# A change to a kernel

A Trainium2 kernel in raw Bass. Each change is traced through the code before it is run; then its result is given, and at the end why.

## The inputs

From the reference program:

~~~python
D_MODEL = 1024
BATCH = 1
SEQ = 128
DEPTH = 2
DEC_BATCH = 1
DEC_SEQ = 512
PAST_LEN = 128
GRID_W = 64
N_EVEN = (DEPTH + 1) // 2
N_ODD = DEPTH // 2
D_MIX = D_MODEL
D_A = D_MIX // 2
H_A = 4
DH_A = D_A // H_A
CHUNK = 128
D_RG = D_MIX // 2
H_RG = 8
BLK_RG = D_RG // H_RG
CONV_W = 4
RG_C = 8.0
HEAD_DIM = 64
N_HEADS = D_MIX // HEAD_DIM
N_KV = 4
GQA = N_HEADS // N_KV
WINDOW = 128
QBLK = 128
ROPE_BASE = 10000.0
D_FF = 4 * D_MODEL
N_MOD = 6
EPS = 1e-6
NEG_INF = -1e30
kernel_name = 'hybrid_dit_gmlp_rglru_swa_step'
~~~

The reference program's inputs, by name, type and shape:

~~~text
x_prompt: float32 [1, 128, 1024]
x_sample: float32 [1, 512, 1024]
c: float32 [1, 1024]
state_rglru: float32 [1, 1, 2, 512]
cache_k: float32 [1, 1, 128, 4, 64]
cache_v: float32 [1, 1, 128, 4, 64]
c_ctx: float32 [1024]
w_mod: float32 [2, 1024, 6144]
b_mod: float32 [2, 6144]
norm_mix_pre: float32 [2, 1024]
norm_mix_post: float32 [2, 1024]
norm_ffn_pre: float32 [2, 1024]
norm_ffn_post: float32 [2, 1024]
w_ffn_in: float32 [2, 1024, 4096]
w_ffn_out: float32 [2, 4096, 1024]
w_in_even: float32 [1, 1024, 2048]
w_out_even: float32 [1, 1024, 1024]
gmlp_norm: float32 [1, 512]
gmlp_ws: float32 [1, 4, 128, 128]
gmlp_bs: float32 [1, 4, 128]
rg_conv_w: float32 [1, 2, 4, 512]
rg_conv_b: float32 [1, 2, 512]
rg_wa: float32 [1, 2, 8, 64, 64]
rg_ba: float32 [1, 2, 512]
rg_wi: float32 [1, 2, 8, 64, 64]
rg_bi: float32 [1, 2, 512]
rg_lambda: float32 [1, 2, 512]
w_qkv: float32 [1, 1024, 1536]
w_out_odd: float32 [1, 1024, 1024]
attn_sink: float32 [1, 16]
~~~

## The kernel

This version passes the check below. Parts that the changes do not touch are left out, as marked.

~~~python
from contextlib import ExitStack
import numpy as np
import concourse.bass as bass
from concourse import mybir
P = 128
D = 1024
KD = D // P
TT = 5
TOK = TT * P
LAT = 4
FF = 4 * D
FC = FF // 512
HD = 64
NKV = 4
N_MOD = 6
RAWN = 2
RING = 6
AS = 6
EPS = 1e-6
AWAY = {(0, 4, 1, 0): "h_first", (0, 4, 1, 1): "h_second", (1, 4, 0, 0): "y_first", (1, 4, 0, 1): "gates",
        (1, 4, 1, 1): "y_second"}
AWAY.update({(layer, c, half, kh): ("ff_first", "ff_second")[kh] for layer, c in ((0, 5), (1, 0), (1, 1), (1, 3), (1, 5))
             for half in (0, 1) for kh in (0, 1)})
HALF = TOK // 2
PAIRS = FF // 256
UNITS = 2 * RING
FFN_BLOCKS = 1 + (2 * 8 + (PAIRS - 2) * 11) // 2
G_MIX, G_FFN, CW, CB, BA, BI, LAM, ST, BS, NCOL = 0, 16, 32, 64, 72, 80, 88, 96, 104, 108
def schedule():
    loads, steps = [], []
    n = dict(block=0, a=0, b=0, m=0)
    def load(kind, **spec):
        blocks = 2 if kind in ("acols", "bcols") else 0
        if kind == "mod":
            spec["away"] = AWAY.get((spec["layer"], spec["c"], spec["half"], spec["kh"]))
        loads.append(dict(kind=kind, first=n["block"], blocks=blocks, m=n["m"], **spec))
        n["block"] += blocks
        return len(loads) - 1
    def step(kind, uses_a=0, uses_b=0, uses_m=0, frees=0, **spec):
        s = dict(kind=kind, a=n["a"], b=n["b"], m=n["m"], split=[], **spec)
        n["a"] += uses_a
        n["b"] += uses_b
        n["m"] += uses_m
        if frees:
            done = n.setdefault("freed", 0)
            s["split"] = list(range(done + RING, done + RING + frees))
            n["freed"] = done + frees
        s["frees"] = frees
        steps.append(s)
        return s
    pend = []
    def flush():
        if pend:
            kind, layer, c, half, k = pend.pop()
            step(kind, uses_m=1, layer=layer, c=c, half=half, n=k)
    cb, nread, nvec = [0], [0], [0]
    def mod_load(layer, c, half):
        ld = load("mod", layer=layer, c=c, half=half, kh=0, n=nread[0], vec=None)
        load("mod", layer=layer, c=c, half=half, kh=1, n=nread[0], vec=None)
        return ld
    def mod(layer, c, half, ld=None):
        flush()
        if ld is None:
            ld = mod_load(layer, c, half)
        step("mod", uses_m=1, layer=layer, c=c, half=half, ld=ld, n=cb[0])
        pend.append(("modfin", layer, c, half, cb[0]))
        cb[0] += 1
        nread[0] += 1
    def apair(what, tile, src, col, ld=None, kh=0):
        if ld is None:
            ld = load("acols", src=src, col=col)
        step("A", uses_a=2, frees=2, what=what, tile=tile, j=loads[ld]["first"], kh=kh)
    def bgroup(what, nb, t, j, ph=None):
        step("B", uses_b=1, frees=4 if t == TT - 1 else 0, what=what, nb=nb, t=t, j=j, ph=ph)
    def bhalf(src, nb, kh):
        return loads[load("bcols", src=src, col=512 * nb, kh=kh)]["first"]
    def bload(src, nb):
        j = bhalf(src, nb, 0)
        bhalf(src, nb, 1)
        return j
    tcount = [0]
    def P_(ph, t, parts=("post", "pre")):
        for part in parts:
            if (part == "post" and ph) or (part == "pre" and ph < 4):
                step(part, ph=ph, t=t, yb=n["b"] - 1)
                if part == "pre" and ph != 2 and (t < TT - 1 or not ph):
                    step("norm", ph=ph, t=t)
    def T_(ph, t, cut=True, groups=False):
        step("T", uses_m=0 if groups else 2, uses_b=2 if groups else 0, ph=ph, t=t, tm=n["m"], tb=n["b"] if groups else None, n=tcount[0])
        if cut:
            cut_()
    def turn_(ph, t):
        of = next(s for s in reversed(steps) if s["kind"] == "T" and s["t"] == t)
        step("turn", ph=ph, t=t, tm=of["tm"], tb=of["tb"])
    def cut_(t=None):
        of = next(s for s in reversed(steps) if s["kind"] == "T" and t in (None, s["t"]))
        step("cut", ph=of["ph"], t=of["t"], tm=of["tm"], tb=of["tb"], n=tcount[0])
        tcount[0] += 1 - of["ph"] % 2
    def normed(ph, t):
        behind = 3 if ph == 2 else 2
        early = ph == 2 and t == TT - 1
        if t >= behind:
            T_(ph, t - behind, cut=early)
            if ph % 2 and t < TT - 1:
                turn_(ph, t - behind)
        P_(ph, t, ("post",))
        if ph % 2 and t == TT - 1:
            turn_(ph, t - behind)
        elif t >= behind and not early:
            cut_()
        P_(ph, t, ("pre",))
        if ph == 2 and t:
            step("norm", ph=ph, t=t - 1)
    def gate_out(layer, c, half):
        step("gout", q=gate_no(layer, c, half))
    def gate_in(layer, c, half):
        step("gin", q=gate_no(layer, c, half), layer=layer, c=c, half=half)
    funits, nproduct = [], [0]
    def ffn(layer, fillers, ahead=None):
        fill = list(fillers)
        ph = 1 if layer == 0 else 3
        first_unit, done = 2 * n["block"], len(funits)
        n["block"] += FFN_BLOCKS
        last_out = [i for i, s in enumerate(steps) if s["kind"] == "B" and s["what"] == "wout" and s["ph"] == ph]
        w1_ld, w2_ld = {}, {}
        def w1_load(p):
            w1_ld[p] = load("w1s", layer=layer, p=p)
        def w2_load(p):
            w2_ld[p] = load("w2s", layer=layer, p=p)
        events = []
        def product(p, name):
            step("P", layer=layer, p=p, name=name, count=nproduct[0])
            nproduct[0] += 1
            events.append(len(steps) - 1)
        def group(p, q):
            step("g", uses_b=1, layer=layer, p=p, nh=q // TT, t=q % TT, by_dve=q < 3)
            events.append(len(steps) - 1)
        def direct(p, f, part):
            step("N", layer=layer, p=p, f=f, part=part)
            events.append(len(steps) - 1)
        w1_load(0)
        w1_load(1)
        w2_load(0)
        asked = fill[0] + (mod_load(*fill.pop(0)),)
        step("norm", ph=ph, t=TT - 1)
        last_norm = len(steps) - 1
        direct(0, 0, 0)
        T_(ph, TT - 2, cut=False, groups=True)
        turn_(ph, TT - 2)
        fourth_turn = len(steps) - 1
        cut_(TT - 3)
        direct(0, 1, 0)
        T_(ph, TT - 1, cut=False, groups=True)
        turn_(ph, TT - 1)
        cut_(TT - 2)
        cut_(TT - 1)
        direct(1, 0, 0)
        direct(1, 1, 0)
        step("comb", layer=layer, c=0)
        step("nsq", layer=layer)
        step("comb", layer=layer, c=1, rest=[(p, (f, 0)) for p in (0, 1) for f in (0, 1)])
        direct(0, 0, 1)
        step("comb", layer=layer, c=2)
        direct(0, 1, 1)
        w1_load(2)
        direct(1, 0, 1)
        direct(1, 1, 1)
        mod(*asked)
        step("comb1", layer=layer)
        for q in range(2 * TT):
            group(0, q)
            if q == 6:
                step("t1_low", layer=layer)
            if q == 7:
                flush()
        for p in range(1, PAIRS - 2):
            asked = fill[0] + (mod_load(*fill.pop(0)),) if fill else None
            w2_load(p)
            w1_load(p + 2)
            q = 0
            for name, ngroups in (("P1", 0), ("P6", 0), ("P2", 0), ("P5", 0), ("P7", 1), ("P4", 1), ("P3", 8)):
                product(p + 1, name)
                for _ in range(ngroups):
                    group(p, q)
                    q += 1
                    if q == 3 and asked:
                        mod(*asked)
                    elif q == 7:
                        flush()
            if p in (1, 2):
                if p == 2:
                    gate_in(layer, 5, 0)
                gate_out(layer, 5, p - 1)
            elif p == 3:
                gate_in(layer, 5, 1)
        w2_load(PAIRS - 2)
        w2_load(PAIRS - 1)
        assert not fill and not pend
        first = bhalf(*ahead, 0) if ahead else None
        for name in ("P1", "P6", "P2", "P5", "P7", "P4", "P3"):
            product(PAIRS - 1, name)
        for t in range(TT):
            step("G2", uses_b=2, layer=layer, t=t, ph=ph + 1)
            events.append(len(steps) - 1)
            if t == 2 and ahead:
                steps[-1]["split"] = [first, first + 1]
            if t == TT - 1 and ahead:
                steps[-1]["split"] = list(range(first + 2, first + RING))
            if ph + 1 < 4:
                normed(ph + 1, t)
            else:
                P_(ph + 1, t)
        n["freed"] = n["block"] - (2 if ahead else 0)
        order = [(p, name) for p in (0, 1) for name in ("A11", "A12", "A21", "A22")] + [(0, kt, nh) for nh in (0, 1) for kt in (0, 1)]
        for p in range(2, PAIRS):
            order += [(p, name) for name in (("A11", "A12", "S2", "S1", "A22", "S4", "S3") if p > 2 else
                                             ("A11", "A12", "A22", "S2", "S1", "S3", "S4"))]
            if p < PAIRS - 1:
                order += [(p - 1, kt, nh) for nh in (0, 1) for kt in (0, 1)]
        order += [(p, kt, nh) for nh in (0, 1) for p in (PAIRS - 2, PAIRS - 1) for kt in (0, 1)]
        assert len(order) == 2 * FFN_BLOCKS - 2
        used, first_use = {}, {}
        def uses(o, e):
            used[o] = e
            first_use.setdefault(o, e)
        for e, i in enumerate(events):
            s = steps[i]
            if s["kind"] == "P":
                uses((s["p"], OPERANDS[s["name"]][0]), e)
            elif s["kind"] == "N":
                for k in ("1", "2"):
                    uses((s["p"], f"A{s['f'] + 1}{k}"), e)
            elif s["kind"] == "g":
                for kt in (0, 1):
                    uses((s["p"], kt, s["nh"]), e)
            else:
                for p in (PAIRS - 2, PAIRS - 1):
                    for kt in (0, 1):
                        for nh in (0, 1):
                            uses((p, kt, nh), e)
        def holder(k):
            return k - UNITS + (2 if k < 2 * UNITS - 2 else 0)
        place, before = {}, -3
        ring_order = [("w1", 0), ("w1", 1)] + [x for p in range(PAIRS - 2) for x in (("w2", p), ("w1", p + 2))] + \
            [("w2", PAIRS - 2), ("w2", PAIRS - 1)]
        of_load = lambda o: ("w1", o[0]) if len(o) == 2 else ("w2", o[0])
        NS = 8
        for k, o in enumerate(order):
            if k < 8:
                at = (-3, -2, -1, -0.5)[k // 2]
            elif k == 8:
                at = 4
            else:
                at = before if before < NS and (k < 2 or place[order[k - 2]] < before) else before + 1
                if k >= UNITS:
                    at = max(at, used[order[holder(k)]])
                r = ring_order.index(of_load(o))
                if r > 1:
                    freed = max(place[x] for x in place if of_load(x) == ring_order[r - 2])
                    at = max(at, freed + (4 if freed < NS else 6))
                if o[-1] in ("S4", "S3"):
                    cycle = NS + 2 * TT + 17 * (o[0] - 3)
                    at = max(at, cycle + 9 if o[0] > 2 else NS + 5)
                if o == (2, "S2"):
                    at = max(at, NS + 4)
                if o == (2, "S1"):
                    at = before
                if o[-1] in ("S2", "S3", "S4"):
                    at = max(at, place[o[0], {"S2": "A11", "S3": "A22", "S4": "A12"}[o[1]]] + 2)
            place[o] = before = min(at, len(events) - TT)
            assert place[o] < first_use[o], (o, place[o], first_use[o])
        index = lambda e: events[e] if e >= 0 else {-3: last_out[7], -2: last_out[8], -1: last_norm, -0.5: fourth_turn}[e]
        for k, o in enumerate(order):
            u = dict(layer=layer, slot=(first_unit + k + (2 if k >= UNITS else 0)) % UNITS, number=done + k, ld=w1_ld[o[0]] if len(o) == 2 else w2_ld[o[0]], of=o)
            if k >= UNITS:
                u["after"] = steps[events[used[order[holder(k)]]]]
            else:
                u["after"] = steps[last_out[TT - 1 if k < 4 else -1]]
            funits.append(u)
            steps[index(place[o])].setdefault("cast", []).append(u)
            if o[-1] in ("S2", "S3", "S4"):
                steps[index(place[o] - 1)].setdefault("add", []).append(u)
            if o[-1] == "S2":
                steps[index(place[o] - 2)].setdefault("add", []).append(dict(layer=layer, ld=u["ld"], of=(o[0], "S1")))
        by_name = {(u["layer"], *u["of"]): u for u in funits}
        for e, i in enumerate(events):
            s = steps[i]
            if s["kind"] == "P":
                s["unit"] = by_name[layer, s["p"], OPERANDS[s["name"]][0]]
                if s["name"] in OUTPUT:
                    late = {"P4": 1, "P3": 0}.get(s["name"], 2) if s["p"] == PAIRS - 1 else 2
                    steps[events[e + late]].setdefault("rest", []).append((s["p"], s["name"]))
            elif s["kind"] == "N":
                s["units"] = [by_name[layer, s["p"], f"A{s['f'] + 1}{k}"] for k in (1, 2)]
                if s["part"]:
                    steps[events[e + (1 if s["p"] == 0 else 9)]].setdefault("rest", []).append((s["p"], (s["f"], s["part"])))
            elif s["kind"] == "g":
                s["units"] = [by_name[layer, s["p"], kt, s["nh"]] for kt in (0, 1)]
            else:
                s["units"] = [[by_name[layer, p, kt, nh] for p in (PAIRS - 2, PAIRS - 1) for kt in (0, 1)] for nh in (0, 1)]
        return first
    for t in range(TT):
        P_(0, t)
    for t in range(3):
        step("xt", t=t)
    step("sheet", uses_m=1)
    mod(0, 0, 0)
    scale_ld = mod_load(0, 1, 0)
    ld = load("acols", src=("w_in",), col=1536)
    for t in range(3, TT):
        step("xt", t=t)
    steps[-1]["split"] = [0, 1]
    mod(0, 1, 0, scale_ld)
    flush()
    for f in range(4):
        step("h0", f=f)
    mod(0, 0, 1)
    step("A0", i=0, j=0)
    mod(0, 1, 1)
    flush()
    step("A0", i=1, j=0)
    for f in range(4, KD):
        step("h0", f=f)
    steps[-1]["split"] = [2, 3, 4, 5]
    apair("xr", 0, ("w_in",), 1536, ld, kh=1)
    step("lambda")
    apair("xr", 2, ("w_in",), 1536 + 256)
    def rg(tile, d):
        step("rg", uses_a=2, tile=tile, d=d)
    def root(tile):
        step("root", tile=tile)
    fill = [(0, 2, 0), (0, 2, 1), (0, 3, 0), (0, 3, 1)]
    after = {("v", 0): [(rg, 0, 0)], ("v", 1): [(rg, 0, 1), (mod, *fill[0])], ("v", 2): [(root, 0)], ("v", 4): [(rg, 1, 0)],
             ("u", 0): [(mod, *fill[1]), (rg, 1, 1), (step, "vroot")], ("u", 1): [(root, 1)], ("u", 2): [(rg, 2, 0), (mod, *fill[2])],
             ("u", 3): [(rg, 2, 1)], ("u", 4): [(root, 2)]}
    for what, nb in (("v", 1), ("u", 0)):
        j = bload(("w_in",), nb)
        for t in range(TT):
            bgroup(what, nb, t, j)
            if (what, t) == ("v", 0):
                step("wst", uses_m=1)
            for act_, *spec in after.get((what, t), []):
                act_(*spec)
            if (what, t) == ("u", 1):
                step("vnorm")
    ld = load("acols", src=("w_in",), col=1024)
    ld2 = load("acols", src=("w_in",), col=1024 + 256)
    j_out = bload(("w_out_even",), 0)
    apair("gate", 0, ("w_in",), 1024, ld)
    step("yb", tile=0, of=steps[-1]["a"])
    for d in (0, 1):
        rg(3, d)
    step("gmlp", uses_a=4)
    gate_out(0, 2, 0)
    gate_out(0, 2, 1)
    step("ybh", tile=0)
    flush()
    for t in (0, 1):
        step("ya", uses_m=1, t=t)
    apair("gate", 2, ("w_in",), 1024 + 256, ld2)
    gated = steps[-1]["a"]
    root(3)
    step("ybl", tile=0)
    step("yb", tile=2, of=gated)
    step("ybh", tile=2)
    gate_in(0, 2, 0)
    gate_in(0, 2, 1)
    step("ybl", tile=2)
    mod(*fill[3])
    for nb in (0, 1):
        j = bload(("w_out_even",), nb) if nb else j_out
        for t in range(TT):
            bgroup("wout", nb, t, j, ph=1)
            if nb == 0 and t + 2 < TT:
                step("ya", uses_m=1, t=t + 2)
            if nb == 0 and t in (1, 3):
                mod(0, 4, t // 2)
            if nb == 0 and t in (0, 4):
                flush()
            if nb:
                normed(1, t)
    j_kv = ffn(0, [(0, 5, 0), (0, 5, 1), (1, 0, 0), (1, 0, 1), (1, 1, 0), (1, 1, 1), (1, 3, 0), (1, 3, 1)], (("w_qkv",), 2))
    bhalf(("w_qkv",), 2, 1)
    j_first = bhalf(("w_qkv",), 0, 0)
    step("l1in")
    units = [(g, t) for t in range(TT) for g in range(NKV)]
    last = len(units) - 1
    def unit(kind, i, **uses):
        step(kind, n=i, g=units[i][0], t=units[i][1], **uses)
    def turn(i, kts):
        step("TR", uses_m=1 if i < NKV else 0, n=i, g=units[i][0], t=units[i][1],
             kts=[kt for kt in kts if kt < len(key_tiles(units[i][1]))])
    def around(i):
        unit("S", i, heads=(0, 1))
        unit("max", i, heads=(0, 1))
        if i:
            unit("sums", i - 1)
        if 2 < i <= 2 + NKV:
            unit("PV", i - 3, uses_m=1)
        if i > 1 + NKV:
            turn(i - 2, (0, 1))
        if i > 2 + NKV:
            unit("rest", i - 3)
        unit("S", i, heads=(2, 3))
        unit("exps", i, heads=(0, 1))
        if i < last:
            unit("Q", i + 1, uses_m=1)
        asked = n["m"] - 1
        unit("max", i, heads=(2,))
        if 2 < i <= 2 + NKV:
            unit("rest", i - 3)
        if i > 1:
            turn(i - 2, (2, 3) if i > 1 + NKV else (0,))
        if i < last:
            unit("queries", i + 1, u=asked)
        unit("max", i, heads=(3,))
        unit("exps", i, heads=(2, 3))
        if i > 1 + NKV:
            unit("PV", i - 2, uses_m=1)
    k_read = {}
    def keys_turned(t, group=None):
        k_read[t] = n["m"]
        step("kT", uses_m=1, t=t, group=group)
    for nb in (2, 0, 1):
        j = j_kv if nb == 2 else j_first if nb == 0 else bload(("w_qkv",), nb)
        if nb == 0:
            bhalf(("w_qkv",), 0, 1)
        for t in range(TT):
            bgroup("qkv", nb, t, j)
            group = n["b"] - 1
            if nb == 2 and t < 3:
                T_(2, TT - 3 + t)
            if nb == 2 and t == 0:
                step("norm", ph=2, t=TT - 1)
            if nb == 2 and t in (2, 3):
                mod(1, 4, t - 2)
            if nb == 2 and t == 4:
                flush()
            if nb == 2 and t > 1:
                keys_turned(t - 2, group - 2)
            if nb == 0 and t < 3:
                keys_turned(TT - 2 + t)
            if nb == 0 and t in (0, 1):
                mod(1, 2, t)
            if nb == 0 and t == 2:
                gate_out(1, 2, 0)
            if nb == 0 and t == 3:
                flush()
            if nb == 0 and t == 4:
                gate_out(1, 2, 1)
            between = nb == 1 and 0 < t < NKV
            if between:
                around(t)
            step("rope", nb=nb, t=t, group=group, pu=k_read[t - 2] if nb == 2 and t > 2 else None)
            if nb == 0 and t == 4:
                unit("Q", 0, uses_m=1)
                unit("queries", 0, u=n["m"] - 1)
            if nb == 1 and t == 0:
                around(0)
        if nb == 2:
            step("kvout", group=group - t)
    for i in range(NKV, last + 1):
        around(i)
    def wout(nb, t, j, **spec):
        bgroup("wout", nb, t, j, ph=3)
        steps[-1].update(spec)
    j0 = bload(("w_out_odd",), 0)
    wout(0, 0, j0, pt=True)
    unit("sums", last)
    turn(last - 1, range(4))
    unit("rest", last - 2)
    wout(0, 1, j0, pt=True)
    turn(last, range(4))
    for i in (last - 1, last):
        unit("PV", i, uses_m=1)
        unit("rest", i)
    for nb in (0, 1):
        j = bload(("w_out_odd",), nb) if nb else j0
        for t in range(2 - 2 * nb, TT):
            if nb == 0 and t == 2:
                gate_in(1, 2, 0)
                gate_in(1, 2, 1)
            wout(nb, t, j)
            if nb:
                normed(3, t)
    ffn(1, [(1, 5, 0), (1, 5, 1)])
    mod_step = {ld: i for i, s in enumerate(steps) if s["kind"] == "mod" for ld in (s["ld"], s["ld"] + 1)}
    ring = [i for i, ld in enumerate(loads) if not ld.get("away")]
    owner = {ld["first"] + b: i for i, ld in enumerate(loads) for b in range(ld["blocks"])}
    pending = [(i, j) for i, s in enumerate(steps) for j in s["split"] if j in owner]
    nused = 0
    for s in steps:
        s["split"], s["soon"] = [], {}
        if s["kind"] == "B" and s["frees"]:
            s["used"] = nused
            nused += 2
    groups = [i for i, s in enumerate(steps) if s["kind"] == "B"]
    behind = {i: k for i, k in zip(groups, groups[1:]) if steps[i]["what"] == steps[k]["what"]}
    at = 0
    last_qkv = [i for i, s in enumerate(steps) if s["kind"] == "B" and s["what"] == "qkv"][-1]
    second_cut = [i for i, s in enumerate(steps) if s["kind"] == "cut" and s["ph"] == 2][1]
    last_turn = [i for i, s in enumerate(steps) if s["kind"] == "cut" and s["ph"] == 2][-2]
    last_g2 = [i for i, s in enumerate(steps) if s["kind"] == "G2" and s["layer"] == 0][-1]
    last_values = [i for i, s in enumerate(steps) if s["kind"] == "PV"][-1]
    first_gates = next(i for i, s in enumerate(steps) if s["kind"] == "A" and s["what"] == "gate")
    second_gates = [i for i, s in enumerate(steps) if s["kind"] == "A" and s["what"] == "gate"][1]
    fourth_out = [i for i, s in enumerate(steps) if s["kind"] == "B" and s["what"] == "wout"][3]
    last_inputs = [i for i, s in enumerate(steps) if s["kind"] == "rg"][-1]
    for i, j in pending:
        rank = [b for w, b in pending if w == i].index(j)
        place = last_inputs if i == first_gates else behind.get(i, i) if rank > 1 else i
        if i == last_qkv and rank > 1:
            place = last_values
        if i == last_g2 and rank:
            place = last_turn if rank > 1 else second_cut
        if i == second_gates:
            place = fourth_out
        if steps[i]["kind"] == "B" and steps[i]["what"] == "wout" and steps[i]["nb"] and rank < 2:
            place = next(k for k in range(i, len(steps)) if steps[k]["kind"] == "cut" and steps[k]["t"] == TT - 1)
        at = max([at, place] + [mod_step[ld] for ld in ring[max(0, ring.index(owner[j]) - 9):max(0, ring.index(owner[j]) - (0 if loads[owner[j] - 1].get("away") else 1))] if ld in mod_step])
        steps[at]["split"].append((j, steps[i]))
        if at == i and i in groups and rank < 2 and steps[i]["what"] != "u":
            steps[i]["soon"][j] = steps[i]["used"] + rank + 1
    return loads, steps, funits
OPERANDS = {"P1": ("A11", "B11"), "P2": ("A12", "B21"), "P3": ("S4", "B22"), "P4": ("A22", "T4"), "P5": ("S1", "T1"),
            "P6": ("S2", "T2"), "P7": ("S3", "T3")}
OUTPUT = {"P2": (0, 0), "P7": (1, 1), "P4": (1, 0), "P3": (0, 1)}
def gate_no(layer, c, half):
    return 4 * layer + 2 * (c == 5) + half
def key_tiles(t):
    if t == 0:
        return [0]
    return sorted([TT] + list(range(max(1, t - 1), min(LAT, t + 1) + 1)), key=key_slot)
def key_slot(k):
    return {0: 0, 1: 1, 2: 2, TT: 3, 3: 4, 4: 5}[k]
def mask_start(t):
    return {0: P, 1: 2 * P, 4: 4 * P}.get(t, 0)
def pv_steps(n):
    return sum(len(key_tiles(t)) for t in range(1, TT) for _ in range(NKV) if t * NKV + _ < n)
def hybrid_step(nc, A):
    f32, f32r, bf16 = mybir.dt.float32, mybir.dt.float32r, mybir.dt.bfloat16
    ALU, ACT, AX = mybir.AluOpType, mybir.ActivationFunctionType, mybir.AxisListType
    LOADS, STEPS, FUNITS = schedule()
    ctx = ExitStack()
    with ctx:
        def sb(name, shape, dt=f32):
            return ctx.enter_context(nc.sbuf_tensor(name, shape, dt))
        def alias(name, shape, dt=f32):
            with nc.sbuf_tensor(name, shape, dt) as t:
                return t
        def sem(name):
            return ctx.enter_context(nc.semaphore(name))
        XT = alias("XT", [P, TT * D], f32r)
        XTF = alias("XTF", [P, TT * D])
        X = sb("X", [P, TT, D])
        EARLY_H = alias("EARLY_H", [P, 2 * KD * TOK])
        HH = sb("HH", [P, KD, TOK], f32r)
        HL = sb("HL", [P, KD, TOK], f32r)
        WHF = alias("WHF", [P, RING * 1024])
        WHU = alias("WHU", [P, UNITS, 512], f32r)
        WH = sb("WH", [P, RING, 1024], f32r)
        WLU = alias("WLU", [P, UNITS, 512], f32r)
        WL = sb("WL", [P, RING, 1024], f32r)
        RAW = sb("RAW", [P, RAWN, 2048])
        MX = alias("MX", [P, 2 * AS * TOK])
        MXR = alias("MXR", [P, 2 * AS * TOK], f32r)
        AH = sb("AH", [P, AS, TOK], f32r)
        AL = sb("AL", [P, AS, TOK], f32r)
        ACCR = alias("ACCR", [P, TT, D], f32r)
        ACC = sb("ACC", [P, TT, D])
        GG = sb("GG", [P, 4, D])
        QS = alias("QS", [P, 2, 512], f32r)
        HFR = alias("HFR", [P, 4 * HALF], f32r)
        HFF = alias("HFF", [P, 4 * HALF])
        HF = sb("HF", [P, KD, P])
        Q2B = sb("Q2B", [P, 512])
        PART = sb("PART", [P, 512])
        GC = sb("GC", [P, 8, 2, 4])
        GCB = sb("GCB", [P, 2, 2, 2, 4])
        GCN = sb("GCN", [P, 2, 2, 2, 4])
        IDN = sb("IDN", [P, P])
        CC = sb("CC", [P, 2, KD])
        CSG = sb("CSG", [P, 2, KD])
        CL = sb("CL", [P, KD, 32])
        MODC = sb("MODC", [P, 2, 4, KD, 2])
        PC = sb("PC", [P, NCOL])
        BC = sb("BC", [P, 2, N_MOD * KD])
        STAT = sb("STAT", [P, TT, 6])
        YSQ = sb("YSQ", [P, TT, 2])
        EPSC = sb("EPSC", [P, 1])
        LG = sb("LG", [P, 4, 8])
        NCL = sb("NCL", [P, 8])
        NS = sb("NS", [P, 8])
        SV = sb("SV", [P, TT, 3])
        AST = sb("AST", [P, 2, 6, 4])
        SINK = sb("SINK", [P, 16])
        NSINK = sb("NSINK", [P, 16])
        ONES = sb("ONES", [P, 32])
        PS = ctx.enter_context(nc.psum_tensor("PS", [P, 8, 512], f32))
        PSF = PS[:, :, :].rearrange("p b n -> p (b n)")
        U = ACC[:, :, 0:512]
        V = ACC[:, :, 512:1024]
        XR = MX[:, 0:2560].rearrange("p (j n) -> p j n", j=4)
        GT = MX[:, 2560:5120].rearrange("p (j n) -> p j n", j=4)
        BD = MX[:, 5120:7168].rearrange("p (w d j n) -> p w d j n", w=2, d=2, j=4)
        GMN = MX[:, 7168:7680]
        YBH, YBL = (MXR[:, c:c + 2560].rearrange("p (j n) -> p j n", j=4) for c in (0, 2560))
        YAH, YAL = ACCR[:, :, 512:1024], MXR[:, 5120:7680].rearrange("p (t n) -> p t n", t=TT)
        GGF = GG[:, :, :].rearrange("p v n -> p (v n)")
        RG = [GGF[:, i * TOK:(i + 1) * TOK] for i in range(6)]
        RR, II, TH = RG[0:2], RG[2:4], RG[4:6]
        WST, WSR = HF[:, 0:4, :], HF[:, 4:8, :]
        SHEET, SHEET2 = HF[0:NCOL, 0, :], HF[0:2 * N_MOD * KD, 1, :]
        KH = AH[:, :, :].rearrange("p s n -> p (s n)")[:, 0:3072].rearrange("p (g n) -> p g n", g=NKV)
        KL = AL[:, :, :].rearrange("p s n -> p (s n)")[:, 0:3072].rearrange("p (g n) -> p g n", g=NKV)
        QK2 = GGF[:, 0:512]
        ROPE = GGF[:, 512:1024].rearrange("p (w t n) -> p w t n", w=2, t=LAT)
        KTOK = GGF[:, 1024:2048].rearrange("p (s n) -> p s n", s=4)
        Q2 = [PART[:, :], Q2B[:, :]]
        Z = GGF.rearrange("p (u h n) -> p u h n", u=2, h=4)
        XCR = alias("XCR", [P, 2 * TOK], f32r)
        XCB = sb("XCB", [P, 2 * TOK])
        XC = [XCB[:, i * TOK:(i + 1) * TOK] for i in range(2)]
        YG = XCB[:, 0:D]
        MASK = XCB[:, 0:896]
        FH = MXR[:, 0:4 * TOK].rearrange("p (s n) -> p s n", s=4)
        FL = MXR[:, 4 * TOK:8 * TOK].rearrange("p (s n) -> p s n", s=4)
        FZ = MX[:, 4 * TOK:8 * TOK].rearrange("p (s n) -> p s n", s=4)
        def quarter(v):
            return v.rearrange("p (k n) -> p k n", k=4)
        LATE = slice(HALF, TOK)
        HLF = EARLY_H[:, KD * TOK:2 * KD * TOK].rearrange("p (k n) -> p k n", k=KD)
        SHI = {"T1": HH[:, 0:4, LATE], "T2": quarter(XT[:, 0:4 * HALF]), "T3": quarter(XCR[:, :]), "T4": quarter(XT[:, 8 * HALF:12 * HALF])}
        SLO = {"T1": HL[:, 0:4, LATE], "T2": quarter(XT[:, 4 * HALF:8 * HALF]), "T3": quarter(HFR[:, :]), "T4": quarter(XT[:, 12 * HALF:16 * HALF])}
        SRAW = {"T1": quarter(GGF[:, 2048:2048 + 4 * HALF]), "T2": quarter(XTF[:, 4 * HALF:8 * HALF]), "T3": quarter(HFF[:, :]),
              "T4": quarter(XTF[:, 12 * HALF:16 * HALF])}
        MOVING = {"B11": (HH[:, 0:4, 0:HALF], HL[:, 0:4, 0:HALF]), "B21": (HH[:, 4:8, 0:HALF], HL[:, 4:8, 0:HALF]),
                  "B22": (HH[:, 4:8, LATE], HL[:, 4:8, LATE]), **{name: (SHI[name], SLO[name]) for name in SHI}}
        PAIR_COLS = (slice(0, 64), slice(64, 192), slice(192, HALF))
        PAIR_TILES = ((0, 2), (0, 1, 3), (1, 2, 4))
        ACCF = ACC.rearrange("p t n -> p (t n)")
        def raw_rows(t, kts):
            return ACC[:, t, P * kts[0]:P * kts[1]].rearrange("p (k n) -> p k n", n=P)
        def early_rows(c, kts):
            if c == 0:
                return raw_rows(0, kts)[:, :, 0:64]
            at = D * (c - 1) + P * kts[0] + 64
            both = ACCF[:, at:at + 2 * (D - 64)].rearrange("p (a m) -> p a m", a=2)[:, :, 0:512]
            return both.rearrange("p a (k n) -> p k a n", n=P)[:, :, :, 0:64]
        def late_rows(c, kts):
            return raw_rows(2, kts)[:, :, 64:P] if c == 0 else raw_rows(c + 2, kts)
        def in_pieces(v, c):
            return v if c == 0 else v.rearrange("p k (a n) -> p k a n", a=2)
        def token_cols(v, t):
            return v[:, :, P * t:P * t + P]
        def ff_tile(slot, t, low):
            return (FL if low else FH)[:, slot, P * t:P * t + P]
        PT_LOAD = next(i for i, ld in enumerate(LOADS) if ld.get("src") == ("w_out_odd",)) + 1
        LAST = TT * NKV - 1
        def weights_t(i, kt):
            if i < NKV:
                return ACC[:, 0, 512 * (i % 2):512 * (i % 2) + 512]
            if i == LAST and kt:
                return HF[:, 4 * (kt - 1):4 * kt, :].rearrange("p h n -> p (h n)")
            if i == LAST:
                return RAW[:, RAW_NO[PT_LOAD] % RAWN, 512 * 3:512 * 4]
            return RAW[:, RAW_NO[PT_LOAD] % RAWN, 512 * kt:512 * kt + 512]
        def vv(t):
            c = AS * TOK * (t // 3) + 3072 + 256 * (t % 3)
            return MX[:, c:c + 256]
        def k_tok(t):
            return KTOK[:, {0: 0, TT: 1}.get(t, 2 + t % 2), :]
        HALF_H = KD * TOK // 2
        EARLY = {2: MX[:, 0:2048], 3: MX[:, 2048:4096], 4: GGF[:, 0:2048],
                 5: EARLY_H[:, HALF_H:HALF_H + 2048], 6: EARLY_H[:, 3 * HALF_H:3 * HALF_H + 2048],
                 7: GGF[:, 2048:4096]}
        PLACES = dict(h_first=EARLY_H[:, 0:2048], h_second=EARLY_H[:, HALF_H:HALF_H + 2048], gates=GGF[:, 2048:4096],
# ... lines 678 to 680 left out
        RAW_NO = {ld: r for r, ld in enumerate(i for i in range(len(LOADS)) if i not in EARLY)}
        RAW_LD = sorted(RAW_NO)
        FF_LOADS = [[i for i, ld in enumerate(LOADS) if ld.get("away") == place] for place in ("ff_first", "ff_second")]
# ... lines 684 to 740 left out
        def upto(eng, pair, n):
            eng.wait_ge(pair[n % 2], n // 2 + 1)
        def input_ready(eng, n):
            for half in (0, 1):
                eng.wait_ge(h_lo[half], n)
        FFN_FIRST = [next(i for i, ld in enumerate(LOADS) if ld["kind"] == "w1s" and ld["layer"] == layer) for layer in (0, 1)]
        BASES = [min(u["number"] for u in FUNITS if u["layer"] == layer) for layer in (0, 1)]
        def nth(j):
            return j - FFN_BLOCKS * sum(j >= first + FFN_BLOCKS for first in FFN_AT)
        FFN_AT = [LOADS[i]["first"] - FFN_BLOCKS for i in FFN_FIRST]
        PRODUCTS = {(s["layer"], s["p"], s["name"]): s["count"] + 1 for s in STEPS if s["kind"] == "P"}
        NUMBER = {(u["layer"], *u["of"]): u["number"] for u in FUNITS}
        LAST_UNIT = {}
        for u in FUNITS:
            LAST_UNIT[u["ld"]] = max(LAST_UNIT.get(u["ld"], 0), u["number"] + 1)
        ADDS = {}
# ... lines 757 to 759 left out
        GROUP_B = {(s["layer"], s["p"]): s["b"] for s in STEPS if s["kind"] == "g"}
        RESTS = {}
# ... lines 762 to 764 left out
        TURNS = {(s["ph"], s["t"]): s for s in STEPS if s["kind"] == "T"}
        LAST_TURNS = {s["t"]: s["m"] + 1 for s in STEPS if s["kind"] == "T" and s["ph"] == 2}
        LAST_GATES = [s["a"] + 1 for s in STEPS if s["kind"] == "A" and s["what"] == "gate"][-1]
        LAST_OUT = [[s["b"] for s in STEPS if s["kind"] == "B" and s["what"] == "wout" and s["ph"] == ph][-1] for ph in (1, 3)]
        FIRST_OUT = next(s["b"] for s in STEPS if s["kind"] == "B" and s["what"] == "wout")
        EARLY_OUT = [s["b"] for s in STEPS if s.get("pt")]
        CHUNK_B = [s["b"] + 1 for s in STEPS if s["kind"] == "G2" and s["t"] == TT - 1]
        PV_M = [s["m"] for s in STEPS if s["kind"] == "PV"]
        KT_M = [s["m"] for s in STEPS if s["kind"] == "kT"][-1]
        SHEET_M = [s["m"] for s in STEPS if s["kind"] == "sheet"][0]
        PART_M = [s["m"] for s in STEPS if s["kind"] == "modfin"]
        MOD_M = [s["m"] for s in STEPS if s["kind"] == "mod"]
        FFN_MODS = [[s["m"] for s in STEPS if s["kind"] == "mod" and LOADS[s["ld"]].get("away") == "ff_first" and
                     (s["layer"], s["c"]) in (((0, 5), (1, 0), (1, 1), (1, 3)), ((1, 5),))[layer]] for layer in (0, 1)]
        YA_M = [s["m"] for s in STEPS if s["kind"] == "ya"]
        Q_M = [s["m"] for s in STEPS if s["kind"] == "Q"]
        TR_M = [s["m"] for s in STEPS if s["kind"] == "TR" and s["n"] < NKV]
        GATE_PART = [s["m"] for s in STEPS if s["kind"] == "modfin" and (s["layer"], s["c"]) == (1, 2)][-1]
        QKV_B = [s["b"] for s in STEPS if s["kind"] == "B" and s["what"] == "qkv"][-1]
        def xt_banks(t):
            return [PS[:, 2 * (t % 3) + q, :] for q in (0, 1)]
        def first_h(f):
            return ACC[:, :, P * f:P * f + P]
        def junk(ph):
            return XCB[:, 0:D] if ph == 0 else GG[:, 2, :] if ph % 2 else GG[:, 0, :]
        OUT_LATE = LOADS[PT_LOAD + 1]["first"] % RING
        assert OUT_LATE + 2 <= RING
        ZX = WHF[:, 1024 * OUT_LATE:1024 * OUT_LATE + 2048].rearrange("p (h n) -> p h n", h=4)
        def weights_of(i):
            if i < NKV:
                return GGF[:, 2048 + 512 * i:2560 + 512 * i].rearrange("p (h n) -> p h n", h=4)
            return (Z[:, 0, :, :], ZX, Z[:, 1, :, :])[(i - NKV) % 3]
        def gate_of(tile):
            return (GT[:, 3, :], XR[:, 3, :], XC[0], XC[1])[tile]
# ... lines 799 to 828 left out
        def pt_bank(i, kt):
            if i >= LAST - 1:
                return PS[:, (3 * (i - LAST + 1) + kt) % 4, :]
            return PS[:, 4 + (pv_steps(i) + kt) % 2, :]
        def pt_copies(eng, copy, i, who, kts):
            for q, (unit, kt, by, _) in enumerate(PT_TILES):
                if unit == i and by == who and kt in kts:
                    upto(eng, pt_mm, q)
                    if i < LAST:
                        upto(eng, m_ready, PV_M[i - 1])
                    else:
                        eng.wait_ge(s_done, 4 * (LAST + 1))
                        upto(eng, m_ready, PV_M[LAST - NKV])
                    copy(weights_t(i, kt), pt_bank(i, kt)).then_inc(pt_ready[who], 1)
        def w_view(ld, b):
            place = raw(ld)
            k = LOADS[ld]["kind"]
            if k == "acols":
                return place.rearrange("p (k n) -> p k n", k=KD)[:, :, P * b:P * b + P]
            return place[:, 1024 * b:1024 * b + 1024]
        def ring_view(buf, ld, j):
            k = LOADS[ld]["kind"]
            if k == "acols":
                return buf[:, j % RING, :].rearrange("p (k n) -> p k n", k=KD)
            return buf[:, j % RING, :]
        DIRECTS = {(s["layer"], s["p"], s["f"], s["part"]): i + 1 for i, s in enumerate(s for s in STEPS if s["kind"] == "N")}
        BLOCK_LOAD = {}
        for i, ld in enumerate(LOADS):
            for b in range(ld["blocks"]):
                BLOCK_LOAD[ld["first"] + b] = (i, b)
        def raw_arrived(eng, ld):
            if LOADS[ld].get("away") in ("ff_first", "ff_second"):
                which = int(LOADS[ld]["away"] == "ff_second")
                eng.wait_ge(ff_in[which], 16 * (FF_LOADS[which].index(ld) + 1))
            elif ld in EARLY:
                eng.wait_ge(early_in[ld], 16)
            else:
                eng.wait_ge(raw_in[RAW_NO[ld] % RAWN], 16 * (RAW_NO[ld] // RAWN + 1))
        def dram_view(ld):
            k = ld["kind"]
            if k == "mod":
                w = A["w_mod"][ld["layer"]].rearrange("(p k) n -> p k n", k=KD)
                c0 = ld["c"] * D + ld["half"] * 512
# ... lines 872 to 882 left out
        def raw(i):
            return EARLY[i] if i in EARLY else RAW[:, RAW_NO[i] % RAWN, :]
        def raw_dst(i, ld):
            k = {"mod": 4, "w2s": 2, "w1s": KD, "acols": KD, "bcols": 4}[ld["kind"]]
            return raw(i).rearrange("p (k n) -> p k n", k=k)
        def a_bank(a):
            base = 1024 * (a % 2) + 256
            return PSF[:, base:base + TOK]
        def m_bank(u):
            return PS[:, 6 + u % 2, :]
        def turned(s, q):
            if s["tb"] is None:
                return m_bank(s["tm"] + q), s["tm"] + q, m_ready, m_free
            return PS[:, 4 + (s["tb"] + q) % 2, :], s["tb"] + q, b_ready, b_free
        def unit_raw(ld, of):
            if len(of) == 3:
                return raw(ld).rearrange("p (k n) -> p k n", k=2)[:, of[1], 512 * of[2]:512 * of[2] + 512]
            f, k = {"A11": (0, 0), "A12": (0, 1), "A21": (1, 0), "S1": (1, 0), "A22": (1, 1), "S2": (0, 0), "S3": (1, 1), "S4": (0, 1)}[of[1]]
            return raw(ld).rearrange("p (k n) -> p k n", k=KD)[:, 4 * k:4 * k + 4, P * f:P * f + P]
        def unit_view(buf, u):
            v = buf[:, u["slot"], :]
            return v.rearrange("p (k n) -> p k n", k=4) if len(u["of"]) == 2 else v
        def out_cols(late):
            return slice(HALF * late, HALF * late + HALF)
        def bank_of(name):
            return PS[:, {"P1": 0, "P2": 0, "P6": 1, "P7": 1, "P5": 2, "P3": 2, "P4": 3}[name], 0:HALF]
        DIRECT = (slice(0, 2 * P), slice(2 * P, TOK))
        NP = PAIRS - 2
        def direct_bank(s):
            cols = DIRECT[s["part"]]
            return PS[:, 2 * s["p"] + s["f"], 0:cols.stop - cols.start]
        def outputs_done(layer, p, t):
            return RESTS[layer, p, ("P4" if t < 2 else "P3") if p > 1 else (1, int(t > 1))]
        def output(slot, name):
            if name in OUTPUT:
                f, late = OUTPUT[name]
                return slot + f, out_cols(late)
            return slot + name[0], DIRECT[name[1]]
        def modc(layer, c):
            return MODC[:, layer, {0: 0, 1: 1, 3: 2, 4: 3}[c], :, :]
        XD = nc.dram_tensor("xd", (TT, P, D), f32).ap()
        GATES = [nc.dram_tensor(f"gates{q}", (2, 512), f32).ap() for q in range(8)]
        block = ctx.enter_context(nc.Block())
        @block.sync
        def _(sp):
# ... lines 928 to 930 left out
            for i, ld in enumerate(LOADS):
# ... lines 932 to 962 left out
                if RAW_NO[i] >= RAWN:
                    old = LOADS[RAW_LD[RAW_NO[i] - RAWN]]
                    if old["kind"] in ("w1s", "w2s"):
                        sp.wait_ge(u_lo, LAST_UNIT[RAW_LD[RAW_NO[i] - RAWN]])
                    elif old["kind"] == "mod" and old["kh"] == 0:
                        sp.wait_ge(mod_read, old["n"] + 1)
                    elif old["kind"] == "mod":
                        upto(sp, m_ready, old["m"])
                    else:
# ... lines 972 to 996 left out
        def _(act):
            own = [0]
            def link(ins):
                own[0] += 1
                ins.then_inc(act_done, 1)
                act.wait_ge(act_done, own[0])
# ... lines 1003 to 1012 left out
            def split(s, soon=False):
                for j, freed_by in s["split"]:
                    if (j in s["soon"]) != soon:
                        continue
                    ld, b = BLOCK_LOAD[j]
                    raw_arrived(act, ld)
                    if soon:
                        act.wait_ge(w_used, s["soon"][j])
                    else:
                        step_done(act, freed_by)
                    nc.scalar.copy(ring_view(WH, ld, j), w_view(ld, b)).then_inc(w_hi, 1)
            def casts(s):
                for u in s.get("cast", ()):
                    raw_arrived(act, u["ld"])
                    step_done(act, u["after"])
                    if u["of"][-1] in ("S1", "S2", "S3", "S4"):
                        act.wait_ge(s_add, ADDS[(u["layer"], *u["of"])])
                    nc.scalar.copy(unit_view(WHU, u), unit_raw(u["ld"], u["of"])).then_inc(u_hi, 1)
            def turn_rows(s):
                ph, t = s["ph"], s["t"]
                v, layer = min(t, 1), ph // 2
                bank, u, ready, free = turned(s, 1)
                act.wait_ge(mod_done, 2 * ph + 2)
                upto(act, ready, u)
                for i in range(4):
                    f = 4 + i
                    ins = nc.scalar.activation(ACC[:, t, P * f:P * f + P], bank[:, P * i:P * i + P], ACT.Identity,
                                               scale=MODC[:, layer, 3, f, v:v + 1], bias=MODC[:, layer, 2, f, v:v + 1])
                ins.then_inc(free[u % 2], 1)
            def rows_cut(s):
                t = s["t"]
                bank, u, ready, free = turned(s, 1)
                upto(act, free, u - 1)
                nc.scalar.copy(token_cols(HH[:, 0:4, :], t), raw_rows(t, (0, 4))).then_inc(f_hi[0], 1)
                upto(act, free, u)
                src = raw_rows(t, (4, 8))
                nc.scalar.copy(token_cols(HH[:, 4:8, :], t), src).then_inc(f_hi[1], 1)
# ... lines 1050 to 1062 left out
            for s in STEPS:
# ... lines 1064 to 1215 left out
                elif k == "ybh":
                    for tile in (s["tile"], s["tile"] + 1):
                        act.wait_ge(yb_made, tile + 1)
                        nc.scalar.copy(YBH[:, tile, :], GT[:, tile, :]).then_inc(yb_hi, 1)
                elif k == "rg":
                    j, d = s["tile"], s["d"]
                    if j and d == 0:
# ... lines 1223 to 1309 left out
            def query_split(i):
                g, t = i % NKV, i // NKV
                if i > 1:
                    upto(pool, m_ready, Q_M[i - 2])
                q = ACC[:, t, 256 * g:256 * g + 256].rearrange("p (h d) -> p h d", h=4)
                hi, lo = (Q2[i % 2].rearrange("p (h w d) -> p h w d", h=4, w=2)[:, :, w, :] for w in (0, 1))
                nc.gpsimd.tensor_copy(hi.bitcast(f32r), q).then_inc(q_hi, 1)
                pool.wait_ge(q_hi, i + 1)
                nc.gpsimd.tensor_tensor(lo, q, hi, ALU.subtract).then_inc(q_split, 1)
# ... lines 1319 to 1382 left out
                    nc.gpsimd.tensor_tensor(unit_view(WLU, u), unit_raw(u["ld"], u["of"]), unit_view(WHU, u).bitcast(f32), ALU.subtract)\
                        .then_inc(u_lo, 1)
        @block.vector
        def _(dve):
            own = [0]
            V_ = nc.vector
            def link(ins):
                own[0] += 1
                ins.then_inc(dve_done, 1)
                dve.wait_ge(dve_done, own[0])
# ... lines 1393 to 1399 left out
            def scans(d, j):
                seg = lambda lo, hi: slice(lo, hi) if d == 0 else slice(hi - 1, lo - 1 if lo else None, -1)
                link(V_.tensor_tensor_scan(TH[d][:, seg(0, P)], RR[d][:, seg(0, P)], II[d][:, seg(0, P)], 0.0, ALU.mult, ALU.add))
                link(V_.tensor_tensor_scan(TH[d][:, seg(P, TOK)], RR[d][:, seg(P, TOK)], II[d][:, seg(P, TOK)],
                                           PC[:, ST + 4 * d + j:ST + 4 * d + j + 1], ALU.mult, ALU.add))
                end = P - 1 if d == 0 else 0
                V_.tensor_copy(NS[:, 4 * d + j:4 * d + j + 1], TH[d][:, end:end + 1]).then_inc(h_ready, 1)
            def remainder(i):
                u, g, t = PV_M[i], i % NKV, i // NKV
                dve.wait_ge(mix_hi, i + 1)
                cols = slice(t * P, t * P + P)
                V_.tensor_tensor(HL[:, 2 * g:2 * g + 2, cols], m_bank(u)[:, 0:256].rearrange("p (k n) -> p k n", k=2),
                                 HH[:, 2 * g:2 * g + 2, cols].bitcast(f32), ALU.subtract).then_inc(m_free[u % 2], 1)
# ... lines 1413 to 1426 left out
            def rests(s):
                for p, name in s.get("rest", ()):
                    slot, cols = output(2 * (p % 2), name)
                    dve.wait_ge(ff_hi, RESTS[s["layer"], p, name])
                    V_.tensor_tensor(FL[:, slot, cols], FZ[:, slot, cols], FH[:, slot, cols].bitcast(f32), ALU.subtract).then_inc(ff_lo, 1)
            def y_in_acc(s):
                if s["ph"] % 2:
                    upto(dve, b_free, s["yb"])
                    upto(dve, b_free, s["yb"] - TT)
                else:
                    upto(dve, b_free, s["yb"] - 1)
                    upto(dve, b_free, s["yb"])
            nmod = nchain = nkt = nscale = 0
            for s in STEPS:
# ... lines 1441 to 1446 left out
                elif k == "lambda":
# ... lines 1448 to 1464 left out
                    V_.tensor_scalar(NCL[:, :], acc, -0.5, None, ALU.mult).then_inc(lam_ready, 1)
                elif k == "mod":
                    u = s["m"]
                    dve.wait_ge(m_ready[u % 2], u // 2 + 1)
# ... lines 1469 to 1616 left out
                        upto(dve, a_free, s["of"] + tile - pair[0])
                        dve.wait_ge(h_sum, tile + 1)
                        V_.tensor_tensor(GT[:, tile, :], GT[:, tile, :], gate_of(tile), ALU.mult).then_inc(yb_made, 1)
                elif k == "ybl":
                    for tile in (s["tile"], s["tile"] + 1):
                        dve.wait_ge(yb_hi, tile + 1)
                        V_.tensor_tensor(YBL[:, tile, :], GT[:, tile, :], YBH[:, tile, :].bitcast(f32), ALU.subtract).then_inc(yb_lo, 1)
                elif k == "rg":
                    j, d = s["tile"], s["d"]
                    upto(dve, a_free, s["a"] + 1)
# ... lines 1627 to 1783 left out
        def _(pe):
            MM = nc.tensor.matmul
            TR = nc.tensor.transpose
            def split3(out, w, x, first, last, reopens=False):
                (wh, wl), (xh, xl) = w, x
                MM(out, wh, xh, start=first, stop=False, skip_group_check=reopens)
                MM(out, wh, xl, start=False, stop=False, skip_group_check=reopens)
                return MM(out, wl, xh, start=False, stop=last, skip_group_check=reopens)
            def a_acquire(a):
                if a >= 2:
                    pe.wait_ge(a_free[a % 2], a // 2)
            def b_acquire(b):
                if b >= 2:
                    pe.wait_ge(b_free[b % 2], b // 2)
            def m_acquire(u):
                if u >= 2:
                    pe.wait_ge(m_free[u % 2], u // 2)
            RANGE = ((0, 256), (256, TOK))
            def first_rows(i, j, kts):
                wh = WH[:, j % RING, :].rearrange("p (k n) -> p k n", k=KD)
                wl = WL[:, j % RING, :].rearrange("p (k n) -> p k n", k=KD)
                for kt in kts:
                    pe.wait_ge(h0_lo, kt + 1)
                    for c0, c1 in RANGE:
                        ins = split3(a_bank(i)[:, c0:c1], (wh[:, kt, :], wl[:, kt, :]), (HH[:, kt, c0:c1], HL[:, kt, c0:c1]),
                                     kt == 0, kt == KD - 1)
                return ins
            for s in STEPS:
                k = s["kind"]
                if k == "sheet":
# ... lines 1814 to 1819 left out
                    TR(m_bank(u)[:, P:P + nb], SHEET2, IDN[0:nb, 0:nb]).then_inc(m_ready[u % 2], 1)
                elif k == "mod":
                    u = s["m"]
                    m_acquire(u)
# ... lines 1824 to 1960 left out
                elif k == "g":
# ... lines 1962 to 1969 left out
                    ins.then_inc(b_ready[b % 2], 1)
                elif k == "rg":
                    j, d = s["tile"], s["d"]
                    if j == 0 and d == 0:
# ... lines 1974 to 2113 left out
                    def transposed(kt):
                        q = base + kt
                        if i == LAST - 1 or (i == LAST and kt == 0):
                            pe.wait_ge(z_ready, 4 * (LAST + 1))
                        elif i == LAST or q >= 2:
                            _, _, by, count = PT_TILES[q - (4 if i == LAST else 2)]
                            pe.wait_ge(pt_ready[by], count)
                        for h in range(4):
                            ins = TR(pt_bank(i, kt)[:, P * h:P * h + P], weights_of(i)[:, h, P * kt:P * kt + P], IDN[:, :])
                        ins.then_inc(pt_mm[q % 2], 1)
                    def values(kt, u):
                        if i < NKV:
                            upto(pe, m_free, TR_M[i])
                        else:
                            _, _, by, count = PT_TILES[base + kt]
                            pe.wait_ge(pt_ready[by], count)
                        pt = weights_t(i, kt).rearrange("p (a s n) -> p s a n", a=2, s=2)
                        for par in (0, 1):
                            ins = MM(PS[64 * par:64 * par + 64, 6 + u % 2, 0:256], vv(keys[kt])[:, HD * g:HD * g + HD],
                                     pt[:, par, :, :], start=(kt == 0), stop=(kt == len(keys) - 1))
                        return ins
# ... lines 2135 to 2153 left out
_W = ["x_prompt", "x_sample", "c", "cache_k", "cache_v", "c_ctx", "w_mod", "b_mod", "norm_mix_post", "norm_ffn_post",
# ... lines 2155 to 2173 left out
def kernel(**inputs):
# ... lines 2175 to 2184 left out
    A = {n: nc.dram_tensor(f"in_{n}", a.shape, mybir.dt.from_np(a.dtype), kind="ExternalInput").ap() for n, a in arrays.items()}
    for n, shape in outs.items():
        A[n] = nc.dram_tensor(f"out_{n}", shape, mybir.dt.float32, kind="ExternalOutput").ap()
# ... lines 2188 to 2193 left out
~~~

## The check

Each version is built for the chip and then run in the instruction-level simulator with its race detector on. The run must end, and the outputs must be finite and agree with the reference within bounds. A version can fail by a data race, a semaphore race, a deadlock, NaN or inf, wrong values, a read of memory that it has not written, or a refusal by the build. The simulator fills memory that was never written with NaN and refuses most reads of bytes that still belong to an earlier tile. The race detector takes semaphore waits and drains, with what follows from them, as order. Queue order serves between TensorE's matmuls and transposes, except in the row-tile case below; on another engine it does not order a compute instruction's write after an earlier compute instruction's read, whatever the distance. It also counts as data races, when nothing orders them, two engines on one PSUM bank and 32-partition quadrant, reads included; two matmuls from different row tiles of one tiling mode into one bank and quadrant; and two Pool instructions in which different Q7 cores both read or both write the same 16 partitions, the cores being counted from each operand's start partition. A wait on an engine's compute instruction covers its earlier compute instructions. Most reads of SBUF or PSUM bytes last written under another tensor's name are refused, padding included.

## Change 1, to the kernel above

~~~diff
--- before.py
+++ after.py
@@ -344,12 +344,14 @@
             if (what, t) == ("u", 1):
                 step("vnorm")
     ld = load("acols", src=("w_in",), col=1024)
+    shift_ld = mod_load(*fill[3])
     ld2 = load("acols", src=("w_in",), col=1024 + 256)
     j_out = bload(("w_out_even",), 0)
     apair("gate", 0, ("w_in",), 1024, ld)
     step("yb", tile=0, of=steps[-1]["a"])
-    for d in (0, 1):
-        rg(3, d)
+    rg(3, 0)
+    mod(*fill[3], shift_ld)
+    rg(3, 1)
     step("gmlp", uses_a=4)
     gate_out(0, 2, 0)
     gate_out(0, 2, 1)
@@ -366,7 +368,6 @@
     gate_in(0, 2, 0)
     gate_in(0, 2, 1)
     step("ybl", tile=2)
-    mod(*fill[3])
     for nb in (0, 1):
         j = bload(("w_out_even",), nb) if nb else j_out
         for t in range(TT):
~~~

### Trace

1. Hunks.
 - Hunk 1: `shift_ld = mod_load(*fill[3])` asks for the two loads of (0,3,1) between the gate loads `ld` and `ld2`. It touches the two RAW slots, `mod_read`, `m_ready` and the load numbering.
 - Hunk 1, second part: `mod(*fill[3], shift_ld)` now sits between `rg(3, 0)` and `rg(3, 1)`. It uses m units (banks 6 and 7).
 - Hunk 2: the old `mod(*fill[3])` after `ybl` goes.

2. Load numbers. (0,0,0) is 0,1; the scale is 2,3; acols 4; (0,0,1) 5,6; (0,1,1) 7,8; the second xr pair 9; v 10,11; fill[0] 12,13; u 14,15; fill[1] 16,17; fill[2] 18,19; `ld` 20; fill[3] 21,22; `ld2` 23; j_out 24,25. `EARLY` holds 2..7, so `RAW_NO` is i-6 here. Slots: `ld` 14→0, kh0 15→1, kh1 16→0, `ld2` 17→1, first half of j_out 18→0, second 19→1.

3. m units by hand: sheet 0; mod 1, modfin 2; mod 3, modfin 4; mod 5, modfin 6; mod 7, modfin 8; wst 9; fill[0] 10, modfin 11; fill[1] 12, modfin 13; fill[2] 14. Nothing between `("u", 2)` and the new load flushes or uses m, so `pend` still holds fill[2]'s modfin and `n["m"]` is 15 at `mod_load`.

4. Does the new `mod` call keep the flush order? It begins with `flush()`, so modfin of fill[2] takes unit 15 and fill[3] takes 16. The `flush()` after `ybh` then emits fill[3]'s modfin as 17, and the flush at wout t=0 finds `pend` empty. The order mod, modfin, mod, modfin stands, and `cb` counts on in step.

5. Can the splits deadlock on the two slots? Blocks: `ld` 12,13; `ld2` 14,15; j_out 16..19. Blocks 12,13 are placed at v t=4, raised to fill[2]'s step by the ring window. For block 14 the window `ring.index(owner[j]) - 9` up to -1 now contains load 21, so `at` rises to the new mod step, and 15,16,17 follow by monotonicity. Blocks 18,19 go to `last_inputs`, rg(3,1), which is later. The consumers (the second gate pair and wout) are later still. No cycle appears in the printed lines.

6. Who guards the slot of kh0 (load 21)? `ld2` reuses it and runs `sp.wait_ge(mod_read, old["n"] + 1)`. Seven mods precede, so `n=nread[0]` is 7 at load time, and no other mod comes between. The wait is for 8, which is fill[3]'s own count. This one is right.

7. Who guards the slot of kh1 (load 22)? Load 24 writes the same slot 0. Its wait is `upto(sp, m_ready, old["m"])`, and `m=n["m"]` was recorded when the load was made: 15. That gives `m_ready[1]` ≥ 8, which is modfin of fill[2]. The mod that reads kh1 is unit 16, signalled on `m_ready[0]` ≥ 9. In the old code `mod_load` ran after `flush()` inside `mod`, so the two numbers agreed.

8. The scale load also records a stale number: 2 against mod 3. Is that a sign that stale values are harmless? Loads 2 and 3 are in `EARLY` and not in `RAW_NO`, so the successor test never looks at them. The FFN's early requests all have an `away` place and lie outside the ring too. Load 22 is neither.

9. Does anything earlier on the SP queue cover it? Before load 24 the queue waits for `mod_read` 8 (for load 23), which the code uses as the release of the kh0 half only; kh1 has its separate wait on `m_ready`. Load 20's split was waited for by load 22 itself. The DMA of load 24 can therefore start while TensorE still reads rows from slot 0 for unit 16. The Trainium skill's architecture page says engines run in parallel and synchronise only through semaphores, so no queue order joins SP to TensorE. The lines between that wait and the DMA are partly left out, and none printed adds a wait for unit 16.

10. Remaining places. The mod uses banks 6/7, while rg and gate use a-banks in 0..3 and B groups 4/5, so no bank is newly shared. The later `bload(("w_out_even",), 1)` loses two ring loads before it, and its slots are then guarded by the j_out halves in the ordinary branch.

11. Forecast: the unprotected overwrite of kh1's slot by the first half of w_out_even should be met first, as an SBUF race between a DMA write and TensorE's reads. It is there on every schedule because the wait names the wrong unit; wrong values would be only its possible consequence.

Verdict before the run: it fails with a data race (chance of passing: 5 in 100).

### Result

The version failed with a data race.

~~~text
RaceCondition: Single-core race (core 0)
WRITE(RAW) without proper synchronization with prior op READ(RAW) which is PE instruction #691, but this WRITE is only synchronized with PE instructions through #690. The current op is SDMA packets on HWDGE queue of SP (qSPDynamicHW) engines 0,1,2,3,4,5,6,7,8,9,10,11,12,13,14,15 (#29 on engine 0).
Prior Instruction I-8701 :  PE Matmult wait:S[raw_in0]>=144 out=[dt.float32@PS_set+3072:[[4096, 32], [1, 512]]] in=[dt.float32@RAW_set:[[4096, 128], [1, 512]], dt.float32@CL_set+128:[[256, 128], [1, 32]]] start_tensor_calc=False stop_tensor_calc=True tile_size=(128, 32) tile_position=(0, 0) 
Current Instruction I-98 :  SP DMACopy wait:S[m_ready1]>=8 out=[dt.float32@RAW_set:[[4096, 128], [512, 4], [1, 512]]] in=[dt.float32@in_w_out_even_set:[[1024, 128], [131072, 4], [1, 512]]] queue=qSPDynamicHW mode=Copy oob_is_err=True cce_op=AluOpType.bypass single_packet=False ant_dge_precooked=True  update:S[raw_in0]+=16
~~~

## Trying a fix

Step 7 of the trace found this fault. The message's `m_ready1`>=8 is the guard of load 24 and covers unit 15; the Matmult reading RAW, after `raw_in0`>=144, belongs to unit 16. The repair must empty `pend` before `mod_load` records `m`. The scale's stale number stays unused, as step 8 says.

~~~diff
--- before.py
+++ after.py
@@ -345,4 +345,5 @@
                 step("vnorm")
     ld = load("acols", src=("w_in",), col=1024)
+    flush()
     shift_ld = mod_load(*fill[3])
     ld2 = load("acols", src=("w_in",), col=1024 + 256)
~~~

With `flush()` first, fill[2]'s modfin takes unit 15 and load 22 records 16. Load 24 then waits for `m_ready[0]` >= 9, the signal of its real reader. The gate pair and `rg(3, 0)` use no m units, so later numbers stay. The modfin now precedes the gate matmuls and needs only earlier work in the printed lines. The remaining risk is a second hazard of the earlier mod in left-out lines. Chance of passing: 85 in 100.

The patched version passed the check.

The run confirms that unit 16 in the guard of load 24 ends the race; the patched version was not run on a chip. The patch cures the fault and keeps the early request. "The repair must empty `pend`" is too strong: any repair that makes that guard name unit 16 would serve. fill[2]'s modfin now precedes the first gate pair, so its place after `rg(3, 0)` is given up. The scale's number stays stale but unused.

## Why change 1 failed

The unit number stored with a kh1 load is SP's only printed word on who reads the slot, so it has to be the unit that the mod will take. A copy of `n["m"]` made at the request is that unit only if no other unit is handed out before the mod. The rule comes from the code and the message. In the passing kernel `mod` made this load itself, after `flush()`, so the two numbers agreed.

A chip is exposed too: the Trainium skill's architecture page orders engines only by semaphores. How often it would strike is not run.

The trace in hindsight. Step 7 decided it, with the unit numbers of steps 3 and 4, and these hold. Step 10 is false about the later `bload(("w_out_even",), 1)`: as many loads precede it as before, and `mod(0, 4, 0)` at wout t=1 asks for its two RAW loads after j_out. The j_out halves therefore guard that mod's loads, while the slots of the later `bload` are guarded by the two mod branches. The verdict did not rest on it. Step 9's doubt, whether a left-out SP line covers unit 16, is settled by the message: the write is synchronised only through PE #690 and races #691. That #690 is the last kh0 read released through `mod_read` is likely, since those PE lines are left out. Step 5's absence of deadlock rested partly on left-out lines; the run reached the race, and the patched version passed.

To carry over. When a load request is moved ahead of the step that consumes it, recompute every counter recorded at request time, and check that any step emitted in between, here the flushed modfin, has not shifted the unit that the buffer's reuse wait must name.
